# A change to a kernel

A Trainium2 kernel in Tile. Each change is traced through the code before it is run; then its result is given, and at the end why.

## The inputs

From the reference program:

~~~python
D_MODEL = 1024
BATCH = 1
SEQ = 512
DEPTH = 1
PLE_DIM = 256
MIX_W = 512
N_BRANCH = 4
POOL_WINDOWS = (2, 4, 8, 16)
POOL_GROUP = MIX_W // len(POOL_WINDOWS)
RWKV_HEAD = 64
RWKV_HEADS = MIX_W // RWKV_HEAD
RWKV_DECAY_RANK = 64
RWKV_A_RANK = 64
RWKV_G_RANK = 128
RWKV_LN_EPS = 64e-5
RWKV_IN = 3 * MIX_W + RWKV_DECAY_RANK + RWKV_A_RANK + RWKV_G_RANK
RWKV_SPLITS = [MIX_W, 2 * MIX_W, 3 * MIX_W, 3 * MIX_W + RWKV_DECAY_RANK,
               3 * MIX_W + RWKV_DECAY_RANK + RWKV_A_RANK]
SG_CHUNK = 128
SG_GROUPS = 4
SG_GROUP_W = MIX_W // SG_GROUPS
SG_LN_EPS = 1e-5
HGRN_EXPAND = 128
HGRN_HEADS = MIX_W // HGRN_EXPAND
HGRN_CHUNK = 64
GATE_FLOOR = 1e-30
D_FF = 2816
CONV_W = 3
NORM_EPS = 1e-6
COL_A = MIX_W
COL_B = RWKV_IN
COL_C = 2 * MIX_W
COL_D = 3 * MIX_W
COL_G = N_BRANCH * D_MODEL
D_IN = COL_A + COL_B + COL_C + COL_D + COL_G
IN_SPLITS = [COL_A, COL_A + COL_B, COL_A + COL_B + COL_C, COL_A + COL_B + COL_C + COL_D]
_first_inputs = setup_inputs
~~~

## The kernel

This version passes the check below. Parts that the changes do not touch are left out, as marked.

~~~python
import math
from contextlib import ExitStack, nullcontext
import concourse.bass as bass
import concourse.tile as tile
from concourse import mybir
from concourse.masks import make_identity
from concourse._compat import with_exitstack
F32 = mybir.dt.float32
F32R = mybir.dt.float32r
I32 = mybir.dt.int32
AF = mybir.ActivationFunctionType
ALU = mybir.AluOpType
AX = mybir.AxisListType
P = 128
T = 512
NT = T // P
D = 1024
KD = D // P
W = 512
KW = W // P
DFF = 2816
KF = DFF // P
PLE = 256
C = 64
NCH = T // C
WB = 256
# ... lines 27 to 32 stand in the diff
                  sg_b, hgrn_lb, hgrn_norm, w_branch, w_out, norm_ffn, ffn_up, ffn_conv, ffn_conv_b, ffn_down,
                  norm_ple, ple_proj, ple_gate, norm_final, out, dbg=None):
    nc = tc.nc
    V, S, G, PE = nc.vector, nc.scalar, nc.gpsimd, nc.tensor
    x2, p2, out2 = x[0], p[0, 0], out[0]
    w_in, pool_w, sg_w, w_branch, w_out = w_in[0], pool_w[0], sg_w[0], w_branch[0], w_out[0]
    ffn_up, ffn_down, ple_proj, ple_gate = ffn_up[0], ffn_down[0], ple_proj[0], ple_gate[0]
    cp = ctx.enter_context(tc.tile_pool(name="cp", bufs=1))
    wp = ctx.enter_context(tc.tile_pool(name="wp", bufs=1))
    hp = ctx.enter_context(tc.tile_pool(name="hp", bufs=1))
    sp = ctx.enter_context(tc.tile_pool(name="sp", bufs=2))
    pm = ctx.enter_context(tc.tile_pool(name="pm", bufs=3, space=bass.MemoryType.PSUM))
    ps = ctx.enter_context(tc.tile_pool(name="ps", bufs=5, space=bass.MemoryType.PSUM))
    dp = ctx.enter_context(tc.tile_pool(name="dp", bufs=2, space=bass.MemoryType.DRAM))
    def mm_ps(name):
        return pm.tile([P, T], F32, tag="mm", name=name)
    def sm_ps(name):
        return ps.tile([P, T], F32, tag="sm", name=name)
    def split(src, hi, lo, lo_eng=V):
        S.copy(hi, src)
        lo_eng.tensor_tensor(lo, src, hi.bitcast(F32), ALU.subtract)
# ... lines 54 to 56 left out
    def urgent(n=4000):
        return tc.high_priority(offset=n)
    def wload(src, a, b, name, early=True):
        g = max(1, 1024 // b)
        res = []
        with (tc.high_priority() if early else nullcontext()):
            for k0 in range(0, a, g):
                kn = min(g, a - k0)
                raw, hi, lo = (wp.tile([P, 1024], dt, tag=tg, name=f"{tg}_{name}{k0}", bufs=nb)
                               for tg, dt, nb in (("wr", F32, NWR), ("wh", F32R, NWS), ("wl", F32R, NWS)))
                raw, hi, lo = (t[:, :kn * b].rearrange("p (a b) -> p a b", a=kn) for t in (raw, hi, lo))
                nc.sync.dma_start(raw, src[:, k0:k0 + kn, :])
                split(raw, hi, lo)
                res += [(hi[:, k, :], lo[:, k, :]) for k in range(kn)]
        return res
    def wcols(w, c0, name, early=True):
        return wload(w[:, c0:c0 + WB].rearrange("(k p) c -> p k c", p=P), KD, WB, name, early)
    def mm3(o, l, r, first, last):
        PE.matmul(o, l[0], r[0], start=first, stop=False)
        PE.matmul(o, l[0], r[1], start=False, stop=False)
        PE.matmul(o, l[1], r[0], start=False, stop=last)
    def gemm(o, w, col, m, first=True, last=True):
        n = len(w)
        for k in range(n):
            mm3(o, [t[:, col:col + P] for t in w[k]], m[k], first and k == 0, last and k == n - 1)
    def gemm_tok(o, w, m, t):
        n = len(w)
        for k in range(n):
            mm3(o, [h[:, t * P:(t + 1) * P] for h in m[k]], w[k], k == 0, k == n - 1)
# ... lines 86 to 92 left out
    ctab = {}
    def load_cols(vecs, name, q=nc.sync):
        rows = sum(n for _, n, _ in vecs)
        st = sp.tile([P, P], F32, tag="vst", name=f"vst_{name}")
        r = 0
        for ap, n, _ in vecs:
            q.dma_start(st[r:r + n, :], ap.rearrange("(n p) -> n p", p=P))
            r += n
        pt = sm_ps(f"pvc_{name}")
        PE.transpose(pt[:, :rows], st[:rows, :], ident[:rows, :rows])
        ct = cp.tile([P, rows], F32, name=f"cols_{name}")
        V.tensor_copy(ct, pt[:, :rows])
        r = 0
        for _, n, key in vecs:
            ctab[key] = ct[:, r:r + n]
            r += n
    phA = ExitStack()
    rg = phA.enter_context(tc.tile_pool(name="rg", bufs=1))
    def rt(name, dt=F32):
        return rg.tile([P, T], dt, tag="r", name=name, bufs=NR)
# ... lines 113 to 119 stand in the diff
    for t in range(NT):
        for i in range(2):
            nc.sync.dma_start(xh[t][i], x2[t * P:(t + 1) * P, i * T:(i + 1) * T])
    load_cols([(norm_mix[0], 8, "nmix")], "a")
    hTt, hT = htile("hT")
    ss = sp.tile([P, 2, NT], F32, tag="st", name="xss")
    for t in range(NT):
# ... lines 127 to 131 left out
    S.activation(rr, rr, AF.Sqrt, scale=1.0 / D, bias=epst[:, 0:1])
# ... lines 133 to 147 left out
    R = rt("Rh")
# ... lines 149 to 164 left out
    m01 = cp.tile([P, 2], F32, name="m01")
    G.memset(m01, 0.0)
    G.memset(m01[0:64, 0:1], 1.0)
    G.memset(m01[64:128, 1:2], 1.0)
    blk64 = cp.tile([P, 2, C], F32, name="blk64")
    V.tensor_copy(blk64, m01.unsqueeze(2).broadcast_to([P, 2, C]))
    blkf = blk64.rearrange("p a b -> p (a b)")
    sid = cp.tile([P, C], F32, name="sid")
    V.tensor_tensor(sid, ident[:, 0:C], ident[:, C:P], ALU.add)
    upr = cp.tile([P, P], F32, name="upr")
# ... lines 175 to 182 stand in the diff
    V.tensor_tensor(slt, sle, sid, ALU.subtract)
    zer = cp.tile([P, C], F32, name="zer")
    G.memset(zer, 0.0)
    omu = cp.tile([P, 14], F32, name="omu")
    V.tensor_scalar(omu, ctab["mu"], -1.0, 1.0, ALU.mult, ALU.add)
    oka = cp.tile([P, 4], F32, name="oka")
    V.tensor_scalar(oka, ctab["ka"], -1.0, 1.0, ALU.mult, ALU.add)
    lbs = cp.tile([P, 6, 4], F32, name="lbs")
# ... lines 191 to 194 left out
    V.tensor_tensor(lbs[:, 3], lbs[:, 2], lbs[:, 2], ALU.subtract)
    V.tensor_scalar(lbs[:, 4], lbs[:, 3], -1.0, 1.0, ALU.mult, ALU.add)
    V.tensor_scalar(lbs[:, 5], lbs[:, 4], -1.0, None, ALU.mult)
    low, oml, noml = lbs[:, 3], lbs[:, 4], lbs[:, 5]
    merged = hp.tile([P, KD, T], F32, tag="mg", name="merged")
    bo = {}
    def branch_out(k, i, src):
# ... lines 202 to 208 stand in the diff
        pt = mm_ps(f"px{name}")
        gemm(pt, w, col, hT)
        m = rt(f"xb{name}")
        S.activation(m, pt, AF.Identity, scale=omu[:, ct:ct + 1])
        V.scalar_tensor_tensor(m[:, 1:], pt[:, :T - 1], ctab["mu"][:, ct:ct + 1], m[:, 1:], ALU.mult, ALU.add)
        return m
    lora = rg.tile([P, W], F32, tag="lora", name="lora")
    nc.sync.dma_start(lora[0:64, :], rwkv_w2[0])
    nc.sync.dma_start(lora[64:128, :], rwkv_a2[0])
    g2t = rg.tile([P, W], F32, tag="g2t", name="g2t")
# ... lines 219 to 224 stand in the diff
        S.activation(m12[0:64, :], t12[0:64, :], AF.Tanh)
# ... lines 226 to 246 stand in the diff
        E3 = ch3(E)
        pa = sm_ps(f"pa{j}")
        PE.matmul(pa, lora[64:128, j * P:(j + 1) * P], m12[64:128, :], start=True, stop=True)
        a = rt(f"a{j}")
        S.activation(a, pa, AF.Sigmoid, bias=ctab["a0"][:, js])
        kk = rt(f"kk{j}")
        S.activation(kk, k, AF.Square, scale=ctab["kk"][:, js])
        pk = sm_ps(f"pk{j}")
        PE.matmul(pk, blkf, kk, start=True, stop=True)
# ... lines 256 to 261 left out
        kp = rt(f"kp{j}")
        V.tensor_scalar(kp, a, ctab["ka"][:, js], oka[:, js], ALU.mult, ALU.add)
        V.tensor_tensor(kp, kp, k, ALU.mult)
        ard = [rg.tile([P, HC, 3 * C], F32, tag="ard", name=f"ard{j}_{i}", bufs=NA) for i in range(2)]
        for i in range(2):
            o, cs = ard[i], slice(i * HC, (i + 1) * HC)
            V.scalar_tensor_tensor(o[:, :, 1:C], kk3[:, cs, 1:], -1.0, E3[:, cs, :C - 1], ALU.mult, ALU.mult)
            V.tensor_scalar(o[:, :, 0:1], kk3[:, cs, 0:1], -1.0, None, ALU.mult)
            V.tensor_tensor(o[:, :, C:2 * C], ch3(r)[:, cs], E3[:, cs], ALU.mult)
            G.tensor_tensor(o[:, :, 2 * C:], bc(sid.unsqueeze(1), HC, C), bc(E3[:, cs, C - 1:C], HC, C), ALU.mult)
# ... lines 272 to 279 stand in the diff
        G.tensor_tensor(rkp, kp, r, ALU.mult)
        pb = sm_ps(f"pb{j}")
# ... lines 282 to 322 stand in the diff
            tv = tmp[:, :s * n].rearrange("p (a b) -> p a b", a=s)
            V.tensor_tensor(tv, U[:, 0:s, s:s + 1].broadcast_to([32, s, n]),
                            U[:, s:s + 1, s + 1:].broadcast_to([32, s, n]), ALU.mult)
            V.tensor_tensor(U[:, 0:s, s + 1:], U[:, 0:s, s + 1:], tv, ALU.add)
        Uf = U.rearrange("p a b -> p (a b)")
# ... lines 328 to 395 stand in the diff
            V.bn_stats(st6[:, c, :], Ys3[:, c, :])
            V.bn_aggr(mv[:, c, :], st6[:, c, :])
        rs = rg.tile([P, NCH], F32, tag="rs", name=f"rs_{j}")
        S.activation(rs, mv[:, :, 1], AF.Sqrt, bias=epst[:, 1:2])
        V.reciprocal(rs, rs)
        V.tensor_tensor(Ys3, Ys3, bc(mv[:, :, 0:1], NCH, C), ALU.subtract)
        V.tensor_tensor(Ys3, Ys3, bc(rs.unsqueeze(2), NCH, C), ALU.mult)
        pyt = sm_ps(f"pyt{j}")
        for c in range(NCH):
            for h in range(2):
                PE.matmul(pyt[hr(h), c * C:(c + 1) * C], Ys3[hr(h), c, :], sid[hr(h)], start=True, stop=True)
        yo = Ys
        S.activation(yo, pyt, AF.Identity, scale=ctab["lnw"][:, js], bias=ctab["lnb"][:, js])
        G.tensor_tensor(yo, yo, bv, ALU.add)
        pgt = sm_ps(f"pgt{j}")
# ... lines 411 to 464 stand in the diff
        V.tensor_scalar(z[:, :n], z[:, :n], 0.044715, 1.0, ALU.mult, ALU.add)
# ... lines 466 to 473 stand in the diff
        for g in range(4):
            PE.transpose(pwt[:, g * P:(g + 1) * P], wst[:, g, :], ident)
        wT = ft("sgwT")
        wT4 = wT.rearrange("p (a b) -> p a b", a=4)
        V.tensor_tensor(wT4, pwt.rearrange("p (a b) -> p a b", a=4), bc(upr.unsqueeze(1), 4, P), ALU.mult)
        l2 = ft("sgl2")[0:2, :]
        r2 = ft("sgr2")[0:2, :]
        G.memset(l2, 1.0)
        nc.scalar.dma_start(l2[0:1, :], sg_ln_b[0:1])
        nc.scalar.dma_start(r2[1:2, :], sg_b.rearrange("l g t -> l (g t)"))
        prs = sm_ps("sgrs")
        PE.matmul(prs[0:1, :], ones[:, 0:1], wT, start=True, stop=True)
        V.tensor_copy(r2[0:1, :], prs[0:1, :])
        pbb = sm_ps("sgbb")
        for g in range(4):
            PE.matmul(pbb[:, g * P:(g + 1) * P], l2[:, g * P:(g + 1) * P], r2[:, g * P:(g + 1) * P],
# ... lines 490 to 502 stand in the diff
        for t in range(NT):
            V.bn_stats(s6[:, t, :], vs[t])
            V.bn_aggr(mv[:, t, :], s6[:, t, :])
        S.activation(rs, mv[:, :, 1], AF.Sqrt, bias=epst[:, 2:3])
# ... lines 507 to 533 stand in the diff
            mf = c64(f"lmt{l}")
            mfv = mf.rearrange("p (b r) -> p b r", b=nb)
            G.affine_select(out=mfv, in_=ones[:, :C].rearrange("p (b r) -> p b r", b=nb),
                            pattern=[[-2 * m, nb], [0, m]], compare_op=ALU.is_ge, fill=0.0, base=0,
                            channel_multiplier=1)
            G.affine_select(out=mfv, in_=mfv, pattern=[[2 * m, nb], [0, m]], compare_op=ALU.is_ge, fill=0.0,
                            base=m - 1, channel_multiplier=-1)
            mi = rg.tile([P, C], I32, tag=f"lm{l}", name=f"lm{l}")
# ... lines 542 to 553 stand in the diff
            h = hb * 2 + hh
            pq = mm_ps(f"phq{h}")
            gemm(pq, wq, hh * P, hT)
            q = hq[h] = rt(f"hq{h}")
            S.activation(q, pq, AF.Sigmoid)
            V.tensor_tensor(q, q, pq, ALU.mult)
        wf = wcols(w_in, hc0 + W + hb * WB, f"hgf{hb}")
        for hh in range(2):
            h = hb * 2 + hh
            hs = slice(h, h + 1)
            pf = mm_ps(f"phf{h}")
            gemm(pf, wf, hh * P, hT)
            Kt = hk[h] = rt(f"hk{h}")
            S.activation(Kt, pf, AF.Sigmoid)
            g = hg[h] = rt(f"hg{h}")
            V.tensor_scalar(g, Kt, oml[:, hs], low[:, hs], ALU.mult, ALU.add)
            V.tensor_scalar(g, g, 1e-30, None, ALU.max)
            V.tensor_scalar(Kt, Kt, noml[:, hs], oml[:, hs], ALU.mult, ALU.add)
    def hgrn_head(h):
        r4 = lambda q: q.rearrange("p (t s) -> p t s", t=NT)
        hs = slice(h, h + 1)
        q, Kt, g = hq[h], hk[h], hg[h]
        pd = sm_ps(f"phd{h}")
        for t in range(NT):
            PE.matmul(pd[:, t * P:(t + 1) * P], Kt[:, t * P:(t + 1) * P], q[:, t * P:(t + 1) * P],
                      start=True, stop=True)
        AT = rt(f"hA{h}")
# ... lines 581 to 587 stand in the diff
            pl = sm_ps(f"phl{h}_{l}")[:, :NT * C]
            for t in range(NT):
                qv = Qt[:, t * P:(t + 1) * P].rearrange("p (b w r) -> p b w r", w=2, r=m)[:, :, 1, :]
                PE.matmul(pl[:, t * C:(t + 1) * C].rearrange("p (b r) -> p b r", r=m),
                          Kt[:, t * P:(t + 1) * P], qv, start=True, stop=True)
            av = AT.rearrange("p (t b w r) -> p t b w r", t=NT, w=2, r=m)[:, :, :, 1, :]
            V.copy_predicated(av, bc(lm[l].rearrange("p (b r) -> p b r", r=m).unsqueeze(1), NT, nb, m),
                              pl.rearrange("p (t b r) -> p t b r", t=NT, r=m))
            Qv = Qt.rearrange("p (b w r) -> p b w r", w=2, r=m)[:, :, 1, :]
# ... lines 597 to 603 stand in the diff
            g = gn
        A1, A2 = rt(f"hA1_{h}"), rt(f"hA2_{h}")
        p1 = sm_ps(f"ph1_{h}")
        for b in range(2):
# ... lines 608 to 614 stand in the diff
            PE.matmul(p2_[:, b * 2 * P:(b + 1) * 2 * P], Kt[:, b * P:(b + 1) * P], Qt[:, 2 * P:],
                      start=True, stop=True)
        S.copy(A2, p2_)
        po = sm_ps(f"pho{h}")
        for t in range(NT):
            terms = [(AT3[:, t, :], t)]
            if t % 2:
                terms.append((A1[:, (t // 2) * P:(t // 2 + 1) * P], t - 1))
# ... lines 623 to 629 left out
        on = rt(f"hon{h}")
        S.activation(on, po, AF.Square)
        rs = rg.tile([P, NT], F32, tag="hrs", name=f"hrs{h}", bufs=2)
        V.tensor_reduce(rs, r4(on), AX.X, ALU.add)
        S.activation(rs, rs, AF.Sqrt, scale=1.0 / P, bias=epst[:, 0:1])
        V.reciprocal(rs, rs)
        V.tensor_tensor(r4(on), r4(po), bc(rs.unsqueeze(2), NT, P), ALU.mult)
        pT = sm_ps(f"phT{h}")
        for t in range(NT):
            PE.transpose(pT[:, t * P:(t + 1) * P], on[:, t * P:(t + 1) * P], ident)
# ... lines 640 to 704 stand in the diff
        return rb.tile([P, T], dt, tag="b", name=name, bufs=NB)
    mT = [(rt(f"mTh{m}", F32R), rt(f"mTl{m}", F32R)) for m in range(KD)]
    for m in range(KD):
        split(merged[:, m, :], *mT[m], G)
    def sums(acc, name):
        pt = sm_ps(f"ps_{name}")
# ... lines 711 to 723 left out
    def scaled(dst, src, m, key, name, ring, lo_eng=G):
# ... lines 725 to 733 left out
    _, x1n = htile("x1n")
    for mb in range(4):
# ... lines 736 to 749 left out
    def split2(src, name):
        hi, lo = at(f"{name}h"), at(f"{name}l")
# ... lines 752 to 754 left out
    R = bt("R")
    S.copy(R, pR)
    def conv(pt, ct, name):
        u, c = bt(f"u{name}"), bt(f"c{name}")
        V.tensor_tensor(u, pt, R, ALU.mult)
        cs = slice(ct, ct + 1)
        S.activation(c, u, AF.Identity, scale=ctab["cw2"][:, cs], bias=ctab["cb"][:, cs])
# ... lines 762 to 785 left out
    pT = []
# ... lines 787 to 795 left out
    _, x2n = htile("x2n")
    acc2 = bt("acc2")
    for mb in range(4):
# ... lines 799 to 813 left out
    for t in range(NT):
        for n in range(2):
            po = mm_ps(f"ppp{t}_{n}")
# ... lines 817 to 819 left out
    for t in range(NT):
        for n in range(2):
            px = sm_ps(f"px2{t}_{n}")
# ... lines 823 to 831 left out
    def ple(nb, t):
        cs = slice((nb % 2) * WB, (nb % 2 + 1) * WB)
        po = mm_ps(f"ppg{nb}_{t}")[:, :WB]
        gemm_tok(po, wpg[nb], x2n, t)
        sg = bt(f"sg{nb}_{t}")[:, :WB]
        S.activation(sg, po, AF.Sigmoid, scale=r2[:, t:t + 1])
# ... lines 838 to 865 left out
def kernel(**inputs):
# ... lines 867 to 872 left out
    arrays, args = {}, []
    for name in _INS:
        a = _np.ascontiguousarray(inputs[name])
        arrays[f"in_{name}_dram"] = a
        args.append(nc.dram_tensor(f"in_{name}_dram", a.shape, _mybir.dt.from_np(a.dtype), kind="ExternalInput").ap())
    for i, (shape, dtype) in enumerate(_OUTS):
        dt = _mybir.dt.from_np(_np.dtype(dtype))
        args.append(nc.dram_tensor(f"out_{i}_dram", shape, dt, kind="ExternalOutput").ap())
# ... lines 881 to 885 left out
~~~

## The check

Each version is built for the chip and then run in the instruction-level simulator with its race detector on. The run must end, and the outputs must be finite and agree with the reference within bounds. A version can fail by a data race, a semaphore race, a deadlock, NaN or inf, wrong values, a read of memory that it has not written, or a refusal by the build. The simulator fills memory that was never written with NaN and refuses most reads of bytes that still belong to an earlier tile. Tile gives a tile its slot at its first write; tiles of one tag take their slots in the order in which the code first writes them, while other ready work may be reordered; a deadlock over slots is found when the kernel is built.

## Change 1, to the kernel above

~~~diff
--- before.py
+++ after.py
@@ -27,6 +27,13 @@
 NR, NF, NB, NWR, NWS, NBO, NA = 20, 8, 9, 3, 4, 8, 4
 NORM_EPS = 1e-6
 GELU_C = 2.0 * math.sqrt(2.0 / math.pi)
+ORDER = """
+lora w.0 x.0.1 x.0.0 x.0.2 prep.0 forms.0 pool.0 pool.1 cols inv.0 !w.1 !x.1.1 !x.1.0 !x.1.2 !prep.1 merge.0.0 merge.0.1 !chain.0 !fin.0 !forms.1 inv.1 !w.2 !x.2.1 !x.2.0 !x.2.2 !prep.2 merge.0.2 merge.0.3
+!chain.1 !fin.1 !forms.2 inv.2 sgp sgv.0 sgv.1 sgn sgu.0 sgu.1 !w.3 !x.3.1 !x.3.0 !x.3.2 !prep.3 !chain.2 !fin.2 !forms.3 inv.3 merge.2.0 merge.2.1 merge.2.2
+masks hv.0 hv.1 !chain.3 !fin.3 hg.0 merge.2.3 out !head.0 !head.1 merge.1.0 merge.1.1 hg.1 !head.2 !head.3
+merge.1.2 merge.1.3 gate.3.0 gate.3.1 gate.3.2 gate.3.3 merge.3.0 merge.3.1 merge.3.2 merge.3.3
+"""
+PHASE_B = True
 @with_exitstack
 def hybrid_kernel(ctx, tc, x, p, norm_mix, w_in, pool_w, pool_scale, rwkv_mu, rwkv_w0, rwkv_w2, rwkv_a0,
                   rwkv_a2, rwkv_g2, rwkv_kk, rwkv_ka, rwkv_rk, rwkv_ln_w, rwkv_ln_b, sg_ln_w, sg_ln_b, sg_w,
@@ -113,7 +120,7 @@
     def ft(name):
         return rg.tile([P, T], F32, tag="f", name=name, bufs=NF)
     def c64(name):
-        return rg.tile([P, C], F32, tag="c64", name=name, bufs=6)
+        return rg.tile([P, C], F32, tag="c64", name=name, bufs=2)
     xq = [rg.tile([P, T], F32, tag="bo", name=f"xq{t}", bufs=NBO) for t in range(NBO)]
     hf = [ft(f"hf{k}") for k in range(KD)]
     xh = [[rt(f"x{t}_{i}") for i in range(2)] for t in range(NT)]
@@ -175,8 +182,8 @@
     G.memset(upr, 1.0)
     G.affine_select(out=upr, in_=upr, pattern=[[1, P]], compare_op=ALU.is_ge, fill=0.0, base=0,
                     channel_multiplier=-1)
-    slt = cp.tile([P, C], F32, name="slt")
-    sle = cp.tile([P, C], F32, name="sle")
+    msk = cp.tile([P, 2 * C], F32, name="msk")
+    slt, sle = msk[:, 0:C], msk[:, C:]
     um = cp.tile([P, P], F32, name="um")
     V.tensor_tensor(um, upr, blkf, ALU.mult)
     V.tensor_tensor(sle, um[:, 0:C], um[:, C:P], ALU.add)
@@ -202,7 +209,7 @@
         hi = rg.tile([P, T], F32R, tag="bo", name=f"boh{k}_{i}", bufs=NBO)
         lo = rg.tile([P, T], F32R, tag="bo", name=f"bol{k}_{i}", bufs=NBO)
         split(src, hi, lo, G)
-        bo.setdefault(k, []).append((hi, lo))
+        bo.setdefault(k, [None] * 4)[i] = (hi, lo)
     def bc(ap, *shape):
         return ap.broadcast_to([P, *shape])
     def xb_tile(w, col, ct, name):
@@ -219,6 +226,7 @@
     nc.sync.dma_start(g2t, rwkv_g2[0])
     m12 = rg.tile([P, T], F32, tag="m12", name="m12")
     lgs = rg.tile([P, T], F32, tag="lgs", name="lgs")
+    ready = set()
     def rwkv_lora():
         wl = wcols(w_in, W + 3 * W, "lora", early=False)
         t12 = xb_tile(wl, 0, 12, "12")
@@ -226,21 +234,30 @@
         S.copy(m12[64:128, :], t12[64:128, :])
         t13 = xb_tile(wl, P, 13, "13")
         S.activation(lgs, t13, AF.Sigmoid)
+        ready.add("lora")
     def ch3(t):
         return t.rearrange("p (c s) -> p c s", c=NCH)
     def hr(h):
         return slice(h * C, (h + 1) * C)
     HC = NCH // 2
-    def bdiag(src, name):
-        o = [rt(f"{name}_{i}") for i in range(2)]
-        for i in range(2):
-            G.tensor_tensor(o[i].rearrange("p (c h s) -> p c h s", c=HC, h=2),
-                            bc(src[:, i * HC:(i + 1) * HC, :].unsqueeze(2), HC, 2, C),
-                            bc(m01.unsqueeze(1).unsqueeze(3), HC, 2, C), ALU.mult)
-        return lambda c: o[c // HC][:, (c % HC) * P:(c % HC + 1) * P]
-    rw = {}
-    def rwkv_prep(j, r, k, v, wd):
+    rw = [{} for _ in range(4)]
+    def c4(t):
+        return t.rearrange("p (c h x) -> p c h x", c=HC, h=2)
+    def rwkv_decay(j):
+        assert "lora" in ready
+        pt = sm_ps(f"pw{j}")
+        PE.matmul(pt, lora[0:64, j * P:(j + 1) * P], m12[0:64, :], start=True, stop=True)
+        wd = rt(f"wd{j}")
+        S.activation(wd, pt, AF.Sigmoid, bias=ctab["w0"][:, j:j + 1])
+        S.activation(wd, wd, AF.Exp, scale=-math.exp(-0.5))
+        rw[j]["wd"] = wd
+    def rwkv_proj(j, q):
+        c = W + q * W + j * P
+        w = wload(w_in[:, c:c + P].rearrange("(k p) c -> p k c", p=P), KD, P, f"rkv{q}_{j}", early=j > 0)
+        rw[j][q] = xb_tile(w, 0, q * 4 + j, f"{q}_{j}")
+    def rwkv_prep(j):
         js = slice(j, j + 1)
+        r, k, v, wd = (rw[j].pop(n) for n in (0, 1, 2, "wd"))
         E = rt(f"E{j}")
         for c in range(NCH):
             V.tensor_tensor_scan(E[:, c * C:(c + 1) * C], wd[:, c * C:(c + 1) * C], zer, 1.0, ALU.mult, ALU.add)
@@ -272,8 +289,6 @@
         Em = nr
         V.reciprocal(Em, E)
         V.tensor_tensor(a, kk, a, ALU.mult)
-        V.tensor_tensor(a, a, Em, ALU.mult)
-        bdB = bdiag(ch3(a), f"bdB{j}")
         rkb = rg.tile([P, P], F32, tag="rkb", name=f"rkb{j}")
         V.tensor_scalar(rkb, blkf, ctab["rk"][:, js], None, ALU.mult)
         rkp = kk
@@ -282,41 +297,54 @@
         PE.matmul(pb, rkb, rkp, start=True, stop=True)
         bv = rt(f"bv{j}")
         V.tensor_tensor(bv, pb, v, ALU.mult)
-        V.tensor_tensor(kp, kp, Em, ALU.mult)
-        bdK = bdiag(ch3(kp), f"bdK{j}")
-        pv = sm_ps(f"pv{j}")
-        for c in range(NCH):
+        BK = [c4(rt(f"BK{j}_{i}")) for i in range(2)]
+        for i in range(2):
+            cs = slice(i * HC, (i + 1) * HC)
+            V.tensor_tensor(BK[i][:, :, 0, :], ch3(a)[:, cs], ch3(Em)[:, cs], ALU.mult)
+            V.tensor_tensor(BK[i][:, :, 1, :], ch3(kp)[:, cs], ch3(Em)[:, cs], ALU.mult)
+        dec = rg.tile([C, NCH, 2], F32, tag="dec", name=f"dec{j}", bufs=2)
+        G.tensor_copy(dec[:, :, 0], E3[0:C, :, C - 1])
+        pe = sm_ps(f"pe{j}")[0:C, 0:NCH]
+        PE.matmul(pe, sid[C:P, :], E3[C:P, :, C - 1], start=True, stop=True, tile_position=(C, 0))
+        S.copy(dec[:, :, 1], pe)
+        M = [c4(rt(f"M{j}_{i}")) for i in range(2)]
+        for h in range(2):
+            pv = ch3(sm_ps(f"pv{j}_{h}"))
+            for c in range(NCH):
+                PE.matmul(pv[C:P, c, :], v[hr(h), c * C:(c + 1) * C], sid[hr(h)], start=True, stop=True,
+                          tile_position=(h * C, C))
+            for i in range(2):
+                S.copy(M[i][C:P, :, h, :], pv[C:P, i * HC:(i + 1) * HC])
+        TA = [rt(f"TA{j}_{i}") for i in range(2)]
+        for i in range(2):
+            pm_ = sm_ps(f"pm{j}_{i}")
+            PE.matmul(pm_[0:C].rearrange("p (c x) -> p c x", c=HC), sid[C:P, :], ard[i][C:P, :, 0:2 * C],
+                      start=True, stop=True, tile_position=(C, 0))
+            S.copy(TA[i][0:C], pm_[0:C])
+        rw[j].update(ard=ard, bv=bv, BK=BK, dec=dec, M=M, TA=TA)
+    def rwkv_forms(j):
+        ard, BK = rw[j]["ard"], rw[j]["BK"]
+        AR = [rt(f"AR{j}_{i}").rearrange("p (c h x) -> p c h x", c=2, h=2) for i in range(4)]
+        BKe = [c4(rt(f"BKe{j}_{i}")) for i in range(2)]
+        scr1 = dp.tile([C, 2 * T], F32, tag="scr1", name=f"scr1_{j}")
+        s1 = scr1.rearrange("s (c h t) -> s c h t", c=NCH, h=2)
+        for q in range(4):
+            i, ci = q // 2, q % 2 * 2
             for h in range(2):
-                PE.matmul(pv[hr(h), c * C:(c + 1) * C], v[hr(h), c * C:(c + 1) * C], sid[hr(h)],
-                          start=True, stop=True)
-        Vt = rt(f"Vt{j}")
-        S.copy(Vt, pv)
-        def forms(bd, names, masks):
-            f = [ch3(rt(f"{n}{j}")) for n in names]
-            for c0 in range(0, NCH, 2):
-                pg = sm_ps(f"pg{names[0]}{j}_{c0}")[:, :6 * C].rearrange("p (c x) -> p c x", c=2)
-                for i in range(2):
-                    PE.matmul(pg[:, i, :], bd(c0 + i), ard[c0 // HC][:, c0 % HC + i, :], start=True, stop=True)
-                for q in range(3):
-                    o, src = f[q][:, c0:c0 + 2], pg[:, :, q * C:(q + 1) * C]
-                    if masks[q] is None:
-                        S.copy(o, src)
-                    else:
-                        V.tensor_tensor(o, src, bc(masks[q].unsqueeze(1), 2, C), ALU.mult)
-            return f
-        Lr, Prb, Bb = forms(bdB, ("Lr", "Prb", "Bb"), (slt, sle, None))
-        scr1 = dp.tile([P, T], F32, tag="scr1", name=f"scr1_{j}")
-        nc.scalar.dma_start(scr1, Lr.rearrange("p c s -> p (c s)"))
+                pg = sm_ps(f"pg{j}_{q}_{h}")[:, :6 * C].rearrange("p (c x) -> p c x", c=2)
+                for c in range(2):
+                    PE.matmul(pg[:, c, :], BK[i][hr(h), ci + c].rearrange("p q s -> p (q s)"),
+                              ard[i][hr(h), ci + c, :], start=True, stop=True)
+                V.tensor_tensor(AR[q][:, :, h, :], pg[:, :, 0:2 * C], bc(msk.unsqueeze(1), 2, 2 * C), ALU.mult)
+                S.copy(BKe[i][:, ci:ci + 2, h, :], pg[:, :, 2 * C:])
+            nc.scalar.dma_start(s1[:, 2 * q:2 * q + 2], AR[q][0:C, :, :, 0:C])
         U = rg.tile([32, 32, 32], F32, tag="U", name=f"U{j}")
-        s1 = scr1.rearrange("(h f s) (c g t) -> h f c s g t", h=2, f=2, c=NCH, g=2)
-        for h in range(2):
-            for f in range(2):
-                q = (nc.scalar, nc.sync)[f]
-                q.dma_start(U[(h * 2 + f) * 8:(h * 2 + f) * 8 + 8], s1[h, f, :, :, f, :])
-        Mak, Prk, Kb = forms(bdK, ("Mak", "Prk", "Kb"), (slt, sle, None))
-        rw[j] = dict(E3=E3, ard=ard, bv=bv, Vt=Vt, Lr=Lr, Prb=Prb, Bb=Bb, Mak=Mak, Prk=Prk, Kb=Kb, U=U)
+        sf = scr1.rearrange("(f s) (c g t) -> f c s g t", f=2, g=2, t=32)
+        for f in range(2):
+            (nc.scalar, nc.sync)[f].dma_start(U[f * 16:(f + 1) * 16], sf[f, :, :, f, :])
+        rw[j].update(AR=AR, BKe=BKe, U=U)
     def rwkv_inverse(j):
-        U, Lr = rw[j]["U"], rw[j]["Lr"]
+        U, AR, ard, TA = (rw[j][n] for n in ("U", "AR", "ard", "TA"))
         tmp = rg.tile([32, 16 * 16], F32, tag="Ut", name=f"Ut{j}")
         for s in range(1, 31):
             n = 31 - s
@@ -328,68 +356,80 @@
         V.memset(Uf[:, 0:1024:33], 1.0)
         scr2 = dp.tile([32, 1024], F32, tag="scr2", name=f"scr2_{j}")
         nc.scalar.dma_start(scr2, Uf)
-        TT = ch3(rt(f"TT{j}"))
-        s2 = scr2.rearrange("(b c) (s t) -> b s c t", c=NCH, s=32)
-        for b_ in range(4):
-            h0 = (b_ % 2) * 32
-            if h0:
-                G.memset(TT[b_ * 32:(b_ + 1) * 32, :, 0:32], 0.0)
-            (nc.scalar, nc.sync)[b_ % 2].dma_start(TT[b_ * 32:(b_ + 1) * 32, :, h0:h0 + 32], s2[b_])
-        Ts = rg.tile([P, NCH, 32], F32, tag="Ts", name=f"Ts{j}")
-        V.transpose(Ts, TT[:, :, 0:32])
-        Ws = rg.tile([P, NCH, 32], F32, tag="Ws", name=f"Ws{j}")
-        pw = sm_ps(f"pW{j}")[:, :NCH * 32].rearrange("p (c x) -> p c x", c=NCH)
-        pt = sm_ps(f"pT{j}")[:, :NCH * 32].rearrange("p (c x) -> p c x", c=NCH)
-        for h in range(2):
-            f0, f1 = slice(h * C, h * C + 32), slice(h * C + 32, h * C + 64)
-            for c in range(NCH):
-                PE.matmul(pw[f1, c, :], Lr[f0, c, 32:], Ts[f0, c, :], start=True, stop=True,
-                          tile_position=(h * C, h * C + 32))
-            V.tensor_copy(Ws[f1], pw[f1])
-            for c in range(NCH):
-                PE.matmul(pt[f0, c, :], Ws[f1, c, :], TT[f1, c, 32:], start=True, stop=True,
-                          tile_position=(h * C + 32, h * C))
-            V.tensor_copy(TT[f0, :, 32:], pt[f0])
+        s2 = scr2.rearrange("(f i c) (s t) -> f i s c t", f=2, i=2, s=32)
+        TT = [t[C:P].rearrange("p (c x) -> p c x", c=2 * HC) for t in TA]
+        lo, hi = slice(0, 32), slice(32, 64)
+        Ts = Ws = rg.tile([P, 2, 2 * HC, 32], F32, tag="Ts", name=f"Ts{j}")
+        for i in range(2):
+            G.memset(TT[i][hi, :, 0:32], 0.0)
+            for f in range(2):
+                (nc.scalar, nc.sync)[f].dma_start(TT[i][f * 32:f * 32 + 32, :, f * 32:f * 32 + 32], s2[f, i])
+        pw = sm_ps(f"pW{j}").rearrange("p (i c x) -> p i c x", i=2, c=2 * HC)
+        pt = sm_ps(f"pT{j}").rearrange("p (i c x) -> p i c x", i=2, c=2 * HC)
+        for i in range(2):
+            V.transpose(Ts[0:32, i], TT[i][lo, :, 0:32])
+            for c in range(2 * HC):
+                q = i * HC + c // 2
+                PE.matmul(pw[96:P, i, c, :], AR[q // 2][0:32, q % 2, c % 2, 32:C], Ts[0:32, i, c, :],
+                          start=True, stop=True, tile_position=(0, 96))
+        V.tensor_copy(Ws[96:P], pw[96:P])
+        for i in range(2):
+            for c in range(2 * HC):
+                PE.matmul(pt[C:96, i, c, :], Ws[96:P, i, c, :], TT[i][hi, c, 32:],
+                          start=True, stop=True, tile_position=(96, C))
+            V.tensor_copy(TT[i][lo, :, 32:], pt[C:96, i])
+        for q in range(4):
+            cs = slice(q % 2 * 2, q % 2 * 2 + 2)
+            G.tensor_copy(AR[q][0:C, :, 0, 0:C], ard[q // 2][0:C, cs, 0:C])
+            G.tensor_copy(AR[q][0:C, :, 1, 0:C], ch4(TA[q // 2])[0:C, cs, 0:C])
         rw[j]["TT"] = TT
+    def ch4(t):
+        return t.rearrange("p (c x) -> p c x", c=HC)
     def rwkv_chain(j):
+        ard, AR, BKe, M, TA, TT, dec = (rw[j][n] for n in ("ard", "AR", "BKe", "M", "TA", "TT", "dec"))
+        Ys = rg.tile([P, T], F32, tag="y", name=f"Ys{j}", bufs=1)
+        Ys3 = ch3(Ys)
+        for c in range(NCH):
+            i, ci = c // HC, c % HC
+            m, ar = M[i][:, ci], AR[c // 2][:, c % 2]
+            ks = slice(0 if c else C, P)
+            two = lambda t: t.rearrange("p (h x) -> p h x", h=2)
+            px = two(sm_ps(f"cx{j}_{c}")[:, :P])
+            py = sm_ps(f"cy{j}_{c}")[:, :C]
+            X = two(rg.tile([P, P], F32, tag="cX", name=f"X{j}_{c}", bufs=2))
+            for h in range(2):
+                PE.matmul(px[C:P, h, :], ar[ks, h, 0:C], m[ks, h, :], start=True, stop=True,
+                          tile_position=(ks.start, C))
+            V.tensor_copy(X[C:P], px[C:P])
+            if c:
+                for h, R in enumerate((ard[i][0:C, ci, C:2 * C], ch4(TA[i])[0:C, ci, C:])):
+                    PE.matmul(py[hr(h)], R, m[0:C, h, :], start=True, stop=False, tile_position=(0, h * C))
+                DS = two(rg.tile([C, P], F32, tag="cD", name=f"D{j}_{c}", bufs=2))
+                G.tensor_tensor(DS, m[0:C], dec[:, c, :].unsqueeze(2).broadcast_to([C, 2, C]), ALU.mult)
+            pu = two(sm_ps(f"cu{j}_{c}")[:, :P])
+            for h in range(2):
+                PE.matmul(pu[0:C, h, :], TT[i][:, 2 * ci + h, :], X[C:P, h, :], start=True, stop=True,
+                          tile_position=(C, 0))
+            V.tensor_copy(m[0:C], pu[0:C])
+            if c < NCH - 1:
+                pst = two(sm_ps(f"cs{j}_{c}")[:, :P])
+                for h in range(2):
+                    PE.matmul(pst[0:C, h, :], BKe[i][:, ci, h, :], m[:, h, :], start=True, stop=True,
+                              tile_position=(0, 0))
+                nx = M[(c + 1) // HC][0:C, (c + 1) % HC]
+                if c:
+                    V.tensor_tensor(nx, DS, pst[0:C], ALU.add)
+                else:
+                    V.tensor_copy(nx, pst[0:C])
+            for h in range(2):
+                PE.matmul(py[hr(h)], ar[:, h, C:], m[:, h, :], start=c == 0, stop=True,
+                          tile_position=(0, h * C))
+            S.copy(Ys3[:, c, :], py)
+        rw[j]["Ys"] = Ys
+    def rwkv_finish(j):
         js = slice(j, j + 1)
-        E3, ard, bv, Vt, Prb, Bb, Mak, Prk, Kb, TT = (rw[j][n] for n in (
-            "E3", "ard", "bv", "Vt", "Prb", "Bb", "Mak", "Prk", "Kb", "TT"))
-        Ys = rg.tile([P, T], F32, tag="y", name=f"Ys{j}", bufs=1)
-        Ys3, Vt3 = ch3(Ys), ch3(Vt)
-        St = Sn = None
-        for c in range(NCH):
-            A, R = (ard[c // HC][:, c % HC, q * C:(q + 1) * C] for q in range(2))
-            px = sm_ps(f"cx{j}_{c}")[:, :C]
-            for h in range(2):
-                PE.matmul(px[hr(h)], Mak[hr(h), c, :], Vt3[hr(h), c, :], start=True, stop=St is None)
-                if St is not None:
-                    PE.matmul(px[hr(h)], A[hr(h)], St[hr(h)], start=False, stop=True)
-            X = c64(f"X{j}_{c}")
-            V.tensor_copy(X, px)
-            pu = sm_ps(f"cu{j}_{c}")[:, :C]
-            for h in range(2):
-                PE.matmul(pu[hr(h)], TT[hr(h), c, :], X[hr(h)], start=True, stop=True)
-            Uc = c64(f"Uc{j}_{c}")
-            V.tensor_copy(Uc, pu)
-            if c < NCH - 1:
-                pst = sm_ps(f"cs{j}_{c}")[:, :C]
-                for h in range(2):
-                    PE.matmul(pst[hr(h)], Kb[hr(h), c, :], Vt3[hr(h), c, :], start=True, stop=False)
-                    PE.matmul(pst[hr(h)], Bb[hr(h), c, :], Uc[hr(h)], start=False, stop=True)
-                Sn = c64(f"S{j}_{c}")
-                if St is None:
-                    V.tensor_copy(Sn, pst)
-                else:
-                    V.scalar_tensor_tensor(Sn, St, E3[:, c, C - 1:C], pst, ALU.mult, ALU.add)
-            py = sm_ps(f"cy{j}_{c}")[:, :C]
-            for h in range(2):
-                PE.matmul(py[hr(h)], Prk[hr(h), c, :], Vt3[hr(h), c, :], start=True, stop=False)
-                if St is not None:
-                    PE.matmul(py[hr(h)], R[hr(h)], St[hr(h)], start=False, stop=False)
-                PE.matmul(py[hr(h)], Prb[hr(h), c, :], Uc[hr(h)], start=False, stop=True)
-            S.copy(Ys3[:, c, :], py)
-            St = Sn
+        Ys, bv = rw[j]["Ys"], rw[j]["bv"]
+        Ys3 = ch3(Ys)
         st6 = rg.tile([P, NCH, 6], F32, tag="st6", name=f"st6_{j}")
         mv = rg.tile([P, NCH, 2], F32, tag="mv", name=f"mv_{j}")
         for c in range(NCH):
@@ -411,54 +451,46 @@
         PE.matmul(pgt, g2t[:, j * P:(j + 1) * P], lgs, start=True, stop=True)
         V.tensor_tensor(yo, yo, pgt, ALU.mult)
         nc.scalar.dma_start(scr3[j * P:(j + 1) * P, :], yo)
+        rw[j]["done"] = True
     scr3 = dp.tile([W, T], F32, tag="scr3", name="scr3", bufs=1)
     def rwkv_out():
+        assert all(r["done"] for r in rw)
         for j in range(4):
             y = ft(f"ry{j}")
             nc.scalar.dma_start(y, scr3[j * P:(j + 1) * P, :])
             branch_out(1, j, y)
-    def rwkv_start(j):
-        pt = sm_ps(f"pw{j}")
-        PE.matmul(pt, lora[0:64, j * P:(j + 1) * P], m12[0:64, :], start=True, stop=True)
-        wd = rt(f"wd{j}")
-        S.activation(wd, pt, AF.Sigmoid, bias=ctab["w0"][:, j:j + 1])
-        S.activation(wd, wd, AF.Exp, scale=-math.exp(-0.5))
-        rkv = {}
-        for q in (1, 0, 2):
-            c = W + q * W + j * P
-            w = wload(w_in[:, c:c + P].rearrange("(k p) c -> p k c", p=P), KD, P, f"rkv{q}_{j}", early=j > 0)
-            rkv[q] = xb_tile(w, 0, q * 4 + j, f"{q}_{j}")
-        rwkv_prep(j, rkv[0], rkv[1], rkv[2], wd)
-    def pool_branch():
-        pw = ft("poolw").rearrange("p (a b) -> p a b", a=4)
-        nc.scalar.dma_start(pw, pool_w.rearrange("g c d -> c g d"))
-        inv = rg.tile([P, 16], F32, tag="inv", name="inv")
-        for i in range(16):
-            G.memset(inv[:, i:i + 1], 1.0 / (i + 1))
-        for gb in range(2):
-            w = wcols(w_in, gb * WB, f"pool{gb}")
-            for gg in range(2):
-                g = gb * 2 + gg
-                win = 2 << g
-                pt = mm_ps(f"ppl{g}")
-                gemm(pt, w, gg * P, hT)
-                a = ft(f"pla{g}")
-                S.copy(a, pt)
-                cur, d = a, 1
-                while d < win:
-                    nx = ft(f"pls{g}_{d}")
-                    G.tensor_copy(nx[:, :d], cur[:, :d])
-                    G.tensor_tensor(nx[:, d:], cur[:, d:], cur[:, :T - d], ALU.add)
-                    cur, d = nx, 2 * d
-                m = ft(f"plm{g}")
-                V.tensor_tensor(m[:, :win], cur[:, :win], inv[:, :win], ALU.mult)
-                V.tensor_scalar(m[:, win:], cur[:, win:], 1.0 / win, None, ALU.mult)
-                V.tensor_tensor(m, m, a, ALU.subtract)
-                po = sm_ps(f"plo{g}")
-                PE.matmul(po, pw[:, g, :], m, start=True, stop=True)
-                y = ft(f"ply{g}")
-                S.activation(y, po, AF.Copy, scale=ctab["psc"][:, g:g + 1])
-                branch_out(0, g, y)
+    pl = {}
+    def pool_group(gb):
+        if not pl:
+            pl["w"] = rg.tile([P, T], F32, tag="bo", name="poolw", bufs=NBO).rearrange("p (a b) -> p a b", a=4)
+            nc.scalar.dma_start(pl["w"], pool_w.rearrange("g c d -> c g d"))
+            pl["inv"] = rg.tile([P, 16], F32, tag="inv", name="inv")
+            for i in range(16):
+                G.memset(pl["inv"][:, i:i + 1], 1.0 / (i + 1))
+        pw, inv = pl["w"], pl["inv"]
+        w = wcols(w_in, gb * WB, f"pool{gb}")
+        for gg in range(2):
+            g = gb * 2 + gg
+            win = 2 << g
+            pt = mm_ps(f"ppl{g}")
+            gemm(pt, w, gg * P, hT)
+            a = ft(f"pla{g}")
+            S.copy(a, pt)
+            cur, d = a, 1
+            while d < win:
+                nx = ft(f"pls{g}_{d}")
+                G.tensor_copy(nx[:, :d], cur[:, :d])
+                G.tensor_tensor(nx[:, d:], cur[:, d:], cur[:, :T - d], ALU.add)
+                cur, d = nx, 2 * d
+            m = ft(f"plm{g}")
+            V.tensor_tensor(m[:, :win], cur[:, :win], inv[:, :win], ALU.mult)
+            V.tensor_scalar(m[:, win:], cur[:, win:], 1.0 / win, None, ALU.mult)
+            V.tensor_tensor(m, m, a, ALU.subtract)
+            po = sm_ps(f"plo{g}")
+            PE.matmul(po, pw[:, g, :], m, start=True, stop=True)
+            y = ft(f"ply{g}")
+            S.activation(y, po, AF.Copy, scale=ctab["psc"][:, g:g + 1])
+            branch_out(0, g, y)
     def gelu_to(dst, pt, n, name):
         z = ft(f"gz{name}")
         S.activation(z[:, :n], pt, AF.Square)
@@ -466,8 +498,9 @@
         V.tensor_tensor(z[:, :n], z[:, :n], pt, ALU.mult)
         S.activation(z[:, :n], z[:, :n], AF.Sigmoid, scale=GELU_C)
         V.tensor_tensor(dst, z[:, :n], pt, ALU.mult)
-    def sg_branch():
-        c0 = W + 1792
+    sgd = {}
+    sg0 = W + 1792
+    def sg_prep():
         wst = ft("sgw").rearrange("p (a b) -> p a b", a=4)
         nc.scalar.dma_start(wst, sg_w.rearrange("g t s -> t g s"))
         pwt = sm_ps("sgwt")
@@ -490,13 +523,16 @@
                       start=True, stop=True)
         bb = ft("sgbb")
         S.copy(bb, pbb)
-        vs = [ft(f"sgv{t}") for t in range(NT)]
-        for vb in range(2):
-            w = wcols(w_in, c0 + W + vb * WB, f"sgv{vb}")
-            for t in range(NT):
-                pt = mm_ps(f"psv{vb}_{t}")[:, :WB]
-                gemm_tok(pt, w, hT, t)
-                gelu_to(vs[t][:, vb * WB:(vb + 1) * WB], pt, WB, f"v{vb}_{t}")
+        sgd.update(wT4=wT4, bb=bb, vs=[ft(f"sgv{t}") for t in range(NT)])
+    def sg_v(vb):
+        vs = sgd["vs"]
+        w = wcols(w_in, sg0 + W + vb * WB, f"sgv{vb}")
+        for t in range(NT):
+            pt = mm_ps(f"psv{vb}_{t}")[:, :WB]
+            gemm_tok(pt, w, hT, t)
+            gelu_to(vs[t][:, vb * WB:(vb + 1) * WB], pt, WB, f"v{vb}_{t}")
+    def sg_norm():
+        vs = sgd["vs"]
         mv = rg.tile([P, NT, 2], F32, tag="sgmv", name="sgmv")
         s6 = rg.tile([P, NT, 6], F32, tag="sgs6", name="sgs6")
         rs = rg.tile([P, NT], F32, tag="sgr", name="sgr")
@@ -507,27 +543,28 @@
         V.reciprocal(rs, rs)
         for t in range(NT):
             V.tensor_scalar(vs[t], vs[t], mv[:, t, 0:1], rs[:, t:t + 1], ALU.subtract, ALU.mult)
-        for ub in range(2):
-            w = wcols(w_in, c0 + ub * WB, f"sgu{ub}")
-            for uu in range(2):
-                g = ub * 2 + uu
-                pt = mm_ps(f"psu{g}")
-                gemm(pt, w, uu * P, hT)
-                u = ft(f"sgu{g}")
-                gelu_to(u, pt, T, f"u{g}")
-                pq = sm_ps(f"psq{g}")
-                for t in range(NT):
-                    PE.matmul(pq[:, t * P:(t + 1) * P], vs[t][:, g * P:(g + 1) * P], wT4[:, g, :],
-                              start=True, stop=True)
-                y = ft(f"sgy{g}")
-                r4 = lambda q: q.rearrange("p (a b) -> p a b", a=NT)
-                V.scalar_tensor_tensor(r4(y), r4(pq), ctab["slw"][:, g:g + 1],
-                                       bc(bb[:, g * P:(g + 1) * P].unsqueeze(1), NT, P), ALU.mult, ALU.add)
-                G.tensor_tensor(y, y, u, ALU.mult)
-                branch_out(2, g, y)
+    def sg_u(ub):
+        vs, wT4, bb = sgd["vs"], sgd["wT4"], sgd["bb"]
+        w = wcols(w_in, sg0 + ub * WB, f"sgu{ub}")
+        for uu in range(2):
+            g = ub * 2 + uu
+            pt = mm_ps(f"psu{g}")
+            gemm(pt, w, uu * P, hT)
+            u = ft(f"sgu{g}")
+            gelu_to(u, pt, T, f"u{g}")
+            pq = sm_ps(f"psq{g}")
+            for t in range(NT):
+                PE.matmul(pq[:, t * P:(t + 1) * P], vs[t][:, g * P:(g + 1) * P], wT4[:, g, :],
+                          start=True, stop=True)
+            y = ft(f"sgy{g}")
+            r4 = lambda q: q.rearrange("p (a b) -> p a b", a=NT)
+            V.scalar_tensor_tensor(r4(y), r4(pq), ctab["slw"][:, g:g + 1],
+                                   bc(bb[:, g * P:(g + 1) * P].unsqueeze(1), NT, P), ALU.mult, ALU.add)
+            G.tensor_tensor(y, y, u, ALU.mult)
+            branch_out(2, g, y)
     hc0 = W + 1792 + 1024
     lm, it, hq, hk, hg = [], [], {}, {}, {}
-    def hgrn_values():
+    def hgrn_masks():
         for l in range(7):
             m = 1 << l
             nb = C // m
@@ -542,12 +579,12 @@
             V.tensor_copy(mi, mf)
             lm.append(mi)
         it.extend(rt(f"hi{t}") for t in range(NT))
-        for ib in range(2):
-            w = wcols(w_in, hc0 + 2 * W + ib * WB, f"hgi{ib}")
-            for t in range(NT):
-                pt = mm_ps(f"phi{ib}_{t}")[:, :WB]
-                gemm_tok(pt, w, hT, t)
-                S.copy(it[t][:, ib * WB:(ib + 1) * WB], pt)
+    def hgrn_v(ib):
+        w = wcols(w_in, hc0 + 2 * W + ib * WB, f"hgi{ib}")
+        for t in range(NT):
+            pt = mm_ps(f"phi{ib}_{t}")[:, :WB]
+            gemm_tok(pt, w, hT, t)
+            S.copy(it[t][:, ib * WB:(ib + 1) * WB], pt)
     def hgrn_gates(hb):
         wq = wcols(w_in, hc0 + hb * WB, f"hgq{hb}")
         for hh in range(2):
@@ -581,7 +618,7 @@
         AT3 = r4(AT)
         V.tensor_tensor(AT3, r4(pd), bc(ident.unsqueeze(1), NT, P), ALU.mult)
         Qt = rt(f"hQ{h}")
-        G.tensor_tensor(Qt, q, g, ALU.mult)
+        V.tensor_tensor(Qt, q, g, ALU.mult)
         for l in range(7):
             m = 1 << l
             nb = C // m
@@ -597,7 +634,7 @@
             Kv = Kt.rearrange("p (b w r) -> p b w r", w=2, r=m)[:, :, 0, :]
             nbt = T // (2 * m)
             tv = g[:, :2 * nbt].rearrange("p (b w) -> p b w", w=2)
-            G.tensor_tensor(Qv, Qv, bc(tv[:, :, 0:1], nbt, m), ALU.mult)
+            V.tensor_tensor(Qv, Qv, bc(tv[:, :, 0:1], nbt, m), ALU.mult)
             G.tensor_tensor(Kv, Kv, bc(tv[:, :, 1:2], nbt, m), ALU.mult)
             gn = rg.tile([P, T // 2], F32, tag="hgt", name=f"hgt{h}_{l}", bufs=2)
             G.tensor_tensor(gn[:, :nbt], tv[:, :, 0], tv[:, :, 1], ALU.mult)
@@ -608,7 +645,7 @@
             PE.matmul(p1[:, b * P:(b + 1) * P], Kt[:, 2 * b * P:(2 * b + 1) * P],
                       Qt[:, (2 * b + 1) * P:(2 * b + 2) * P], start=True, stop=True)
         S.copy(A1[:, :2 * P], p1[:, :2 * P])
-        G.tensor_tensor(Qt[:, 3 * P:], Qt[:, 3 * P:], bc(g[:, 2:3], P), ALU.mult)
+        V.tensor_tensor(Qt[:, 3 * P:], Qt[:, 3 * P:], bc(g[:, 2:3], P), ALU.mult)
         G.tensor_tensor(Kt[:, :P], Kt[:, :P], bc(g[:, 1:2], P), ALU.mult)
         p2_ = sm_ps(f"ph2_{h}")
         for b in range(2):
@@ -640,65 +677,46 @@
         y = rt(f"hy{h}")
         S.activation(y, pT, AF.Copy, scale=ctab["hn"][:, hs])
         branch_out(3, h, y)
-    def gates(k, mb, ring):
+    def gates(k, mb):
         wg = wcols(w_in, 4864 + k * D + mb * WB, f"g{k}_{mb}")
-        gts = []
+        gts[k, mb] = o = []
         for i in range(2):
             pg = mm_ps(f"pgate{k}_{mb}_{i}")
             gemm(pg, wg, i * P, hT)
-            gts.append(ring(f"gt{k}_{mb}_{i}"))
-            S.activation(gts[i], pg, AF.Sigmoid)
-        return gts
-    def merge(k, mbs=range(4), first=False, early=None):
-        for mb in mbs:
-            c = mb * WB
-            gts = early[mb] if early else gates(k, mb, ft)
-            wb = wload(w_branch[k][:, c:c + WB].rearrange("(k p) c -> p k c", p=P), KW, WB, f"br{k}_{mb}")
-            for i in range(2):
-                pb = mm_ps(f"pbr{k}_{mb}_{i}")
-                gemm(pb, wb, i * P, bo[k])
-                mo = merged[:, mb * 2 + i, :]
-                if first:
-                    V.tensor_tensor(mo, gts[i], pb, ALU.mult)
-                else:
-                    V.tensor_tensor(gts[i], gts[i], pb, ALU.mult)
-                    (V if k == 3 else G).tensor_tensor(mo, mo, gts[i], ALU.add)
-    def now(f, *args):
-        with urgent():
-            f(*args)
-    rwkv_lora()
-    rwkv_start(0)
-    pool_branch()
-    load_cols([(ffn_conv[0, i], 2 * KF, f"cw{i}") for i in range(2)], "c")
-    load_cols([(ffn_conv[0, 2], 2 * KF, "cw2"), (ffn_conv_b[0], 2 * KF, "cb")], "d")
-    rwkv_inverse(0)
-    now(rwkv_start, 1)
-    merge(0, range(0, 2), True)
-    now(rwkv_chain, 0)
-    rwkv_inverse(1)
-    now(rwkv_start, 2)
-    merge(0, range(2, 4), True)
-    now(rwkv_chain, 1)
-    sg_branch()
-    rwkv_inverse(2)
-    now(rwkv_start, 3)
-    now(rwkv_chain, 2)
-    merge(2, range(0, 3))
-    rwkv_inverse(3)
-    hgrn_values()
-    now(rwkv_chain, 3)
-    hgrn_gates(0)
-    merge(2, range(3, 4))
-    rwkv_out()
-    for h in range(2):
-        now(hgrn_head, h)
-    merge(1, range(0, 2))
-    hgrn_gates(1)
-    for h in range(2, 4):
-        now(hgrn_head, h)
-    merge(1, range(2, 4))
-    g3 = [gates(3, mb, ft) for mb in range(4)]
-    merge(3, early=g3)
+            o.append(ft(f"gt{k}_{mb}_{i}"))
+            S.activation(o[i], pg, AF.Sigmoid)
+    gts, seen = {}, set()
+    def merge(k, mb):
+        if (k, mb) not in gts:
+            gates(k, mb)
+        wb = wload(w_branch[k][:, mb * WB:(mb + 1) * WB].rearrange("(k p) c -> p k c", p=P), KW, WB, f"br{k}_{mb}")
+        for i in range(2):
+            g = gts[k, mb][i]
+            pb = mm_ps(f"pbr{k}_{mb}_{i}")
+            gemm(pb, wb, i * P, bo[k])
+            mo = merged[:, mb * 2 + i, :]
+            if (mb, i) not in seen:
+                seen.add((mb, i))
+                V.tensor_tensor(mo, g, pb, ALU.mult)
+            else:
+                V.tensor_tensor(g, g, pb, ALU.mult)
+                (V if k == 3 else G).tensor_tensor(mo, mo, g, ALU.add)
+    def conv_cols():
+        load_cols([(ffn_conv[0, i], 2 * KF, f"cw{i}") for i in range(2)], "c")
+        load_cols([(ffn_conv[0, 2], 2 * KF, "cw2"), (ffn_conv_b[0], 2 * KF, "cb")], "d")
+    tasks = dict(lora=rwkv_lora, w=rwkv_decay, x=rwkv_proj, prep=rwkv_prep, forms=rwkv_forms, inv=rwkv_inverse,
+                 chain=rwkv_chain, fin=rwkv_finish, out=rwkv_out,
+                 pool=pool_group, cols=conv_cols, sgp=sg_prep, sgv=sg_v, sgn=sg_norm, sgu=sg_u,
+                 masks=hgrn_masks, hv=hgrn_v, hg=hgrn_gates, head=hgrn_head, gate=gates, merge=merge)
+    for task in ORDER.split():
+        f, *args = task.lstrip("!").split(".")
+        with (urgent() if task[0] == "!" else nullcontext()):
+            tasks[f](*map(int, args))
+    if not PHASE_B:
+        for k in range(KD):
+            nc.sync.dma_start(out2.rearrange("a (b c) -> (a b) c", b=2)[k * P:(k + 1) * P, :], merged[:, k, :])
+        phA.close()
+        return
     def at(name, dt=F32R):
         return rb.tile([P, T], dt, tag="act", name=name, bufs=2 * KF)
     def bt(name, dt=F32):
~~~

### Trace

1. Inventory, in diff order.
- `ORDER` and `PHASE_B = True` are new module names.
- `c64` drops from 6 slots to 2.
- `slt`, `sle` become halves of `msk` [128,128].
- `bo[k]` is indexed by `i`.
- `ready` is a trace-time set.
- `bdiag` goes. `rwkv_start` splits into `rwkv_decay` and `rwkv_proj`.
- `rwkv_prep` now makes `BK`, `dec`, `M`, `TA`. `rwkv_forms` makes `AR`, `BKe`, `scr1` [64,1024], `U`.
- `rwkv_inverse` uses `TA[C:P]` as TT and one `Ts`/`Ws` tile.
- `rwkv_chain` uses tags `cX`, `cD`. `rwkv_finish` splits off.
- Pool, sg, hgrn, gates and merge become tasks; `poolw` moves from tag `f` to `bo`.
- Three G products in `hgrn_head` move to V.

2. Task parsing. `x.0.1` gives `rwkv_proj(0, 1)`, storing key 1. The pop `(0, 1, 2, "wd")` binds r, k, v, wd, matching the old `rkv[0], rkv[1], rkv[2], wd`. `cols` has an empty args list. `ch4` is defined after `rwkv_inverse`, but both precede the task loop. `fin.3` precedes `out`, so the `done` assert holds. Every `merge.0.mb` precedes any other merge of that mb, so `seen` writes `merged` first. `if not PHASE_B` is not taken.

3. Forms, j=0, q=0, h=1. The stationary operand is `BK[0][64:128, 0]`, [64,2,64] seen as [64,128]; the moving one is `ard[0][64:128, 0, :]`, N=192. Output rows 0:64 come from B, rows 64:128 from K; columns are A, R and scaled identity. Each h has its own `pg` tile, hence its own bank, so the two row tiles do not meet in a bank. Does the mask fit rows now meaning (B,K) instead of (head 0, head 1)? `slt` and `sle` repeat the same 64-row pattern in both halves through `blkf` and `sid`, so it does. The last trip, q=3, uses i=1, ci=2 and chunks 6, 7.

4. Scratch layout. `s1[:, 2*q:2*q+2]` and `AR[q][0:C, :, :, 0:C]` are both [64,2,2,64]. Columns of `scr1` are chunk*128+h*64+t. `sf` splits 1024 columns as c=16, g=2, t=32, so c = 2*chunk+h. U row = f*16+2*chunk+h. Reading back, `"(f i c)"` gives f*16+i*8+c with c = 2*(chunk%4)+h, the same row. Chunk 5, head 1: 11 = 8+3, i=1, c=3, agreeing with `q = i * HC + c // 2` = 5 and `c % 2` = 1.

5. Is every byte of TT written? Low rows, columns 0:32: f=0 DMA. High rows, 32:64: f=1 DMA. High rows, 0:32: `G.memset(TT[i][hi, :, 0:32], 0.0)`. Low rows, 32:64: the copy from `pt[C:96, i]`. The set is complete. `pw` reads rows 0:32 and writes 96:128 at (0,96); `pt` reads `Ws[96:P]` with `TT[i][hi]`, physically 96:128, and writes 64:96 at (96,64). Positions match the operands. `V.transpose` takes partitions 64:96 to 0:32, 8 blocks of 32x32. It has one input, so the two-input quadrant hazard does not arise; the Trainium skill does not say that output must share the quadrant.

6. The `AR` overwrite. `G.tensor_copy(AR[q][0:C, :, 0, 0:C], ...)` replaces L with A after the `scr1` DMA and the `pw` matmuls read L. Both readers precede it in code on a tracked tile, so the write waits. Head 1 takes A from `TA[0:C]`, filled in prep by a matmul with `sid[C:P, :]`, an identity, N=4*128=512, exactly one bank.

7. Chain.
- c=0: `ks` is 64:128, so the unwritten `m[0:C]` is not read. px writes rows 64:128; X goes to pu at (64,0). `V.tensor_copy(m[0:C], pu[0:C])` fills U before `pst` and `py` read all 128 rows. `nx` = `M[0][0:C, 1]` gets the state.
- c=3: px uses A against the state and Mak against V. py starts with R against the state, `start=True, stop=False`. DS reads the state before U overwrites it. `nx` = `M[1][0:C, 0]` gets DS + pst. The closing py adds Prb·U + Prk·V with `start=False`.
- c=7: no pst; DS is written and never read, harmless.

In py, does h=1's start clear h=0's bits? By the Trainium skill (PSUM page) the clear covers only quadrants written: 0,1 against 2,3. The two h=0 matmuls both start at row 0, and matmuls land in issue order. No other group uses that tile.

8. `dec`. Head 0 comes from `E3[0:C, :, C-1]`, head 1 through `sid[C:P]` to rows 0:64; both columns are written before chain. `dec[:, c, :]` expands [64,2] to [64,2,64]. GpSimd touches only SBUF there: `m`, `dec`, DS. The sum with `pst` is on V with one PSUM input. `M[C:P]` is written for both h and both i by `S.copy`. The two `pv` tiles separate the row tiles.

9. Slots of tag r, NR=20. After inverse 0: bv, M2, TA2, AR4, BKe2 = 11. Prep 1 adds at most r, k, v, E, a, kk, nr, kp = 8, giving 19 if the left-out lines make only `nr`; at BK: v, E, a, nr, kp, bv plus 2, again 19. Even one more would fit, and chain 0, which takes no r tile, frees ten. `!chain.0` and `!fin.0` precede `!forms.1`, which then starts at 7 and reaches 13. Masks add 4 to 11. ard holds 4 of NA=4 until chain.0; dec 2 of 2. U, Ts and y have one slot, each finished before its next first write.

10. Tag bo. `poolw` plus three groups is 7. The last reader of `poolw` is the g=3 matmul, before `branch_out(0, 3, y)`, so that call sees 6 live and gets 2. Heads 0 and 1 ask for bo while `bo[1]` holds eight; `merge.1.*` takes only f, mm and weight slots, so it can run and free them. Tag f: six long-lived sg tiles plus z, u or u, y is 8 of 8. Gates 3 take 8.

11. PSUM sm, 5 slots: chain holds px, py, pu or py, pst, at most three. Inverse holds two.

12. Space. cX +1024, cD +1024, dec +128, c64 from 1536 to 512 (-1024), Ts/Ws 2048 both ways, msk unchanged: net +1152 bytes. Bytes visible: wp 45056; merged 16384; hT, if sixteen tiles, 32768; r, f, bo 73728; ard 12288; lora, g2t, m12, lgs, y 10240; U, Ut, Ts 7168; cX, cD, dec, c64 2688; hgt, lm, rkb 4352; small ones about 600; cp about 4900; sp about 1100. The sum is about 211,300 against about 212,800. Left-out tiles make this inexact, so a refusal for space stays possible, not shown.

13. V moves in `hgrn_head`: `Qt`, `q`, `g` all start at partition 0, all SBUF, legal. `c64` with 2 slots now serves only `lmt{l}`, consumed by `V.tensor_copy(mi, mf)` each trip.

14. Weighing. No fault follows from the printed lines. The riskiest new access is the shared state/U area `m[0:C]`, closed by DS and the R matmuls standing before `V.tensor_copy(m[0:C], pu[0:C])`. Residual doubt lies in the SBUF total and the cross-quadrant transpose. The forecast is a pass.

Verdict before the run: it passes the check (chance of passing: 75 in 100).

### Result

The version passed the check.

## Why change 1 passed

A near version failed with a data race:

~~~text
PsumBankConflict: PSUM bank conflict (core 0): PE WRITE(pv0_0_515) and the earlier PE WRITE(pv0_0_515) both use PSUM bank 6, partitions 64-95, and nothing orders them: the earlier instruction is PE instruction #244 and engine PE is only synchronized with PE instructions through #209. PSUM collision: two Tensor Engine matmuls from different row tiles (stationary operands at SBUF partitions 0 and 64, tiling mode 64x64) write the same PSUM bank quadrant (partitions 64-127 and 64-127) without ordering. The PE array runs different row tiles of one tiling mode concurrently; on trn2 this is NRT error 1004 (PSUM_COLLISION) at 4 or more fp32 columns per matmul and silently wrong sums at 1-2 columns.
[cut]
~~~

From that version to this one:

~~~diff
--- before.py
+++ after.py
@@ -309,12 +309,11 @@
         S.copy(dec[:, :, 1], pe)
         M = [c4(rt(f"M{j}_{i}")) for i in range(2)]
-        for i in range(2):
-            pv = c4(sm_ps(f"pv{j}_{i}"))
-            for c in range(HC):
-                t0 = (i * HC + c) * C
-                for h in range(2):
-                    PE.matmul(pv[C:P, c, h, :], v[hr(h), t0:t0 + C], sid[hr(h)], start=True, stop=True,
-                              tile_position=(h * C, C))
-            S.copy(M[i][C:P], pv[C:P])
+        for h in range(2):
+            pv = ch3(sm_ps(f"pv{j}_{h}"))
+            for c in range(NCH):
+                PE.matmul(pv[C:P, c, :], v[hr(h), c * C:(c + 1) * C], sid[hr(h)], start=True, stop=True,
+                          tile_position=(h * C, C))
+            for i in range(2):
+                S.copy(M[i][C:P, :, h, :], pv[C:P, i * HC:(i + 1) * HC])
         TA = [rt(f"TA{j}_{i}") for i in range(2)]
         for i in range(2):
@@ -330,14 +329,14 @@
         scr1 = dp.tile([C, 2 * T], F32, tag="scr1", name=f"scr1_{j}")
         s1 = scr1.rearrange("s (c h t) -> s c h t", c=NCH, h=2)
-        for c in range(NCH):
-            i, ci = c // HC, c % HC
-            pg = sm_ps(f"pg{j}_{c}")[:, :6 * C].rearrange("p (h x) -> p h x", h=2)
+        for q in range(4):
+            i, ci = q // 2, q % 2 * 2
             for h in range(2):
-                PE.matmul(pg[:, h, :], BK[i][hr(h), ci].rearrange("p q s -> p (q s)"), ard[i][hr(h), ci, :],
-                          start=True, stop=True)
-            V.tensor_tensor(AR[c // 2][:, c % 2], pg[:, :, 0:2 * C], bc(msk.unsqueeze(1), 2, 2 * C), ALU.mult)
-            S.copy(BKe[i][:, ci], pg[:, :, 2 * C:])
-            if c % 2:
-                nc.scalar.dma_start(s1[:, c - 1:c + 1], AR[c // 2][0:C, :, :, 0:C])
+                pg = sm_ps(f"pg{j}_{q}_{h}")[:, :6 * C].rearrange("p (c x) -> p c x", c=2)
+                for c in range(2):
+                    PE.matmul(pg[:, c, :], BK[i][hr(h), ci + c].rearrange("p q s -> p (q s)"),
+                              ard[i][hr(h), ci + c, :], start=True, stop=True)
+                V.tensor_tensor(AR[q][:, :, h, :], pg[:, :, 0:2 * C], bc(msk.unsqueeze(1), 2, 2 * C), ALU.mult)
+                S.copy(BKe[i][:, ci:ci + 2, h, :], pg[:, :, 2 * C:])
+            nc.scalar.dma_start(s1[:, 2 * q:2 * q + 2], AR[q][0:C, :, :, 0:C])
         U = rg.tile([32, 32, 32], F32, tag="U", name=f"U{j}")
         sf = scr1.rearrange("(f s) (c g t) -> f c s g t", f=2, g=2, t=32)
~~~

The easiest break is two TensorE row tiles writing one PSUM bank quadrant. Head 0 of `v` sits at rows 0:64 and head 1 at rows 64:128, yet both must land on output rows 64:128.

The near version put both heads into one tile: `PE.matmul(pv[C:P, c, h, :], v[hr(h), t0:t0 + C], ...)` with `tile_position=(h * C, C)`. Its message names `pv0_0_515` twice, stationary operands at partitions 0 and 64, and nothing ordering them.

The passing version moves `h` outward, `pv = ch3(sm_ps(f"pv{j}_{h}"))`. Each bank-sized tile then receives one row tile only, and `M[i][C:P, :, h, :]` restores the layout in the copy. `pg{j}_{q}_{h}` does the same in `rwkv_forms`, where the near version's `pg[:, h, :]` put both heads in one tile; no run reached that pair, so a conflict there is likely, not run.

The rule comes from the message and the Trainium skill's PSUM page: TensorE queue order does not cover different row tiles of one tiling mode that write the same bank quadrant, so here each row tile gets its own PSUM tile. The earlier kernel's `pv[hr(h), ...]` tied output rows to input rows, so its heads wrote different quadrants; its `forms` contracted over all 128 rows.

On a chip. No chip run of this version is shown, and a pass in the simulator leaves that open.

The trace in hindsight. The forecast was right. Step 8 decided it with "The two `pv` tiles separate the row tiles", and step 3 closed `pg` the same way. Recounted: 11, 19 and 13 slots of `r` and the +1152 bytes hold. Step 14 ranked `m[0:C]` as the riskiest access, while the near run shows `pv` was the place that had broken. Steps 9 and 12 rested on left-out lines. The pass settles the doubts about space, slots and the transpose from partitions 64:96 to 0:32 for the build and simulator only.

To carry over. When a change moves per-head matmuls so that operands at different start partitions write the same output partitions, check for each PSUM tile that no two row tiles of one tiling mode write a given bank quadrant without a wait or an explicit drain between them, since TensorE issue order does not separate row tiles of one tiling mode.
